# A change to a kernel

A Trainium2 kernel in raw Bass. Each change is traced through the code before it is run; then its result is given, and at the end why.

## The inputs

From the reference program:

~~~python
D_MODEL = 1024
BATCH = 1
SEQ = 256
DEPTH = 2
DEC_BATCH = 8
DEC_SEQ = 8
PAST_LEN = 256
PAGE_SIZE = 128
N_EVEN = (DEPTH + 1) // 2
N_ODD = DEPTH // 2
H_A = 4
DK_A = 128
DV_A = 128
CONV_A = 4
CHUNK_A = 64
QKV_A = H_A * (2 * DK_A + DV_A)
D_B = 512
CONV_B = 3
IN_EVEN = QKV_A + H_A * DV_A + 2 * H_A + 3 * D_B
CAT_EVEN = H_A * DV_A + D_B
H_C = 16
HD_C = 64
BRANCHES = ((128, 1), (512, 4), (2048, 16))
WINDOW_MAX = 2048
BAND_BLK = 128
N_GROUPS = 4
E_PER_GROUP = 8
TOP_K_IN_GROUP = 2
D_EXPERT = 256
EPS = 1e-6
kernel_name = 'hybrid_deltanet_shortconv_dilatedattn_hmoe_step'
~~~

The reference program's inputs, by name, type and shape:

~~~text
x_prompt: float32 [1, 256, 1024]
x_sample: float32 [8, 8, 1024]
state_a_ssm: float32 [1, 8, 4, 128, 128]
state_a_conv: float32 [1, 8, 3, 1536]
state_b_conv: float32 [1, 8, 2, 512]
cache_c_k: float32 [1, 8, 256, 16, 64]
cache_c_v: float32 [1, 8, 256, 16, 64]
c_prompt: float32 [1, 1024]
c_sample: float32 [8, 1024]
w_ada: float32 [2, 1024, 6144]
b_ada: float32 [2, 6144]
norm1: float32 [2, 1024]
norm2: float32 [2, 1024]
norm_f: float32 [1024]
w_in_even: float32 [1, 1024, 3592]
conv_a_w: float32 [1, 4, 1536]
a_log: float32 [1, 4]
dt_bias: float32 [1, 4]
o_gain_a: float32 [1, 128]
conv_b_w: float32 [1, 3, 512]
w_out_even: float32 [1, 1024, 1024]
w_qkv_odd: float32 [1, 1024, 3072]
w_out_odd: float32 [1, 1024, 1024]
w_router_group: float32 [2, 1024, 4]
b_router_group: float32 [2, 4]
w_router_expert: float32 [2, 1024, 32]
b_router_expert: float32 [2, 32]
w_exp_gate: float32 [2, 4, 8, 1024, 256]
w_exp_up: float32 [2, 4, 8, 1024, 256]
w_exp_down: float32 [2, 4, 8, 256, 1024]
~~~

## The kernel

This version passes the check below. Parts that the changes do not touch are left out, as marked.

~~~python
from contextlib import ExitStack
import numpy as np
# ... lines 3 to 8 stand in the diff
AX = mybir.AxisListType
P = 128
D = 1024
C = D // P
NP_, NS, NB = 256, 64, 8
LS = NS // NB
T = NP_ + NS
# ... lines 16 to 23 left out
NG, NE, DE = 4, 8, 256
SLOTS = 128
R = 6
# ... lines 27 to 32 stand in the diff
    i = i[None, :]
    out = {"ident": j == i, "ones": np.ones((P, P)), "upto": j <= i, "after": j > i}
# ... lines 35 to 61 left out
def trunk_program(nc, I, O):
# ... lines 63 to 72 left out
    with ExitStack() as ctx:
        def sb(name, shape, dt=F32):
            return ctx.enter_context(nc.sbuf_tensor(name, shape, dt))
        def sem(name):
            return ctx.enter_context(nc.semaphore(name))
        ring = sb("ring", [P, R, U])
        const = sb("const", [P, NCONST])
        xT = sb("xT", [P, C, T])
        hT = sb("hT", [P, C, T])
        scratch = sb("scratch", [P, C, T])
        rstd = sb("rstd", [P, T])
        mod = sb("mod", [P, 2, 6, C, NCOND])
        gainA = sb("gainA", [P, C, NCOND])
        cols = sb("cols", [P, C, 26])
        condT = sb("condT", [P, C, NCOND])
        small = sb("small", [P, 3, 40])
        flag = sb("flag", [1, 1], I32)
# ... lines 90 to 96 stand in the diff
        modrows = [x[0:NCOND, :].rearrange("p (u n) -> p u n", u=2) for x in
# ... lines 98 to 109 stand in the diff
                    ("qkg", 12 * P), ("XT", 12 * P), ("LT", 12 * P), ("PB", 12 * P), ("vb", 12 * P)])
        AT_AT = 12 * EW + 12 * T + 4 * T + 4 * EW + 4 * T + 4 * T + 8 * T + 12 * P
# ... lines 112 to 122 left out
        kd = scratch[:, :, :].rearrange("p c t -> p (c t)")[:, 0:12 * P].rearrange("p (t h i) -> p t h i", t=3, h=H)
# ... lines 124 to 128 left out
        kTm = arena[:, AT_AT:AT_AT + H * NB * NS].rearrange("p (h b i) -> p h b i", h=H, b=NB)
        ue = arena[0:NS, AT_AT + 2048:AT_AT + 3072].rearrange("p (b v) -> p b v", b=NB)
        convacc = A0["gam"][:, 0:2 * EW].rearrange("p (u e) -> p u e", u=2)
        S0 = tiny[:, :].rearrange("p (h v) -> p h v", h=H)
        rowsA0 = arena[0:28, 20000:20000 + 1536]
        rowsB0 = arena[0:19, 21600:21600 + 512]
        rowsM0 = arena[0:26, 22200:22200 + D]
        xload = arena[:, 23300:23300 + 3 * D].rearrange("p (t d) -> p t d", t=3)
        colsA = sb("colsA", [P, 12, 28])
        colsB = sb("colsB", [P, 4, 19])
        colsO = sb("colsO", [P, 1])
        wab = sb("wab", [P, C, 8])
        dtb = sb("dtb", [P, 2, 4])
        wr = [sb("wr", [P, C, 36]), arena[:, 27200:27200 + C * 36].rearrange("p (c n) -> p c n", c=C)]
        br = [sb("br", [P, 36]), arena[:, 27500:27536]]
        gab = sb("gab", [P, 3, 8])
        gg = sb("gg", [P, 3, 4])
        sc8 = sb("sc8", [P, 3, 16])
        beta = sb("beta", [P, 3, 4])
        nbe = sb("nbe", [P, 3, 4])
        gcols = sb("gcols", [P, 3, 8])
        egc = sb("egc", [P, 3, 8])
        bconv = scratch[:, :, :].rearrange("p c t -> p (c t)")[:, 12 * P:12 * P + 2 * EW].rearrange("p (u e) -> p u e", u=2)
        osq = A0["bx"][:, 0:H * T].rearrange("p (m t) -> p m t", t=T)
        l2col = sb("l2col", [P, 3, 8])
        oncol = sb("oncol", [P, 3, H])
        onehot = sb("onehot", [P, 3, NG])
# ... lines 156 to 159 left out
        A1 = carve([("qkv", 24 * T), ("vtok", 3 * D), ("Kc", 2 * D), ("Vc", 2 * 2 * D), ("KT", C * 256),
                    ("qbd", 2 * QB), ("sc", 2 * 384), ("pr", 2 * 384), ("pT", 2 * 384), ("scS", 2 * T), ("prS", 2 * T),
# ... lines 162 to 164 left out
        ktok = scratch[:, :, :].rearrange("p c t -> p (c t)")[:, 0:2 * D].rearrange("p (u d) -> p u d", u=2)
# ... lines 166 to 169 left out
        scr = A1["sc"].rearrange("p (u j) -> p u j", u=2)
# ... lines 171 to 174 left out
        stat = sb("stat", [P, 2, 8])
        statS = sb("statS", [P, 2, 8])
# ... lines 177 to 193 stand in the diff
        gslot = sb("gslot", [P, NG * NE])
        bank = [ctx.enter_context(nc.psum_tensor(f"bank{i}", [P, 512], F32)) for i in range(NBANK)]
# ... lines 196 to 216 left out
        def ada_turn(part, l, u):
            fills(part, ("turn", l, u), ("dve", ("mod", l, u)))
# ... lines 219 to 436 left out
        unit_of, nunit = {}, 0
# ... lines 438 to 450 left out
        unit_loaded = [sem(f"unit_loaded{i}") for i in range(R)]
# ... lines 452 to 456 left out
        def need_unit(pe, n):
            pe.wait_ge(unit_loaded[n % R], 16 * (n // R + 1))
        def slot(n, width=256):
            return ring[:, n % R, :].rearrange("p (c n) -> p c n", n=width)
# ... lines 461 to 491 left out
        ORDER = {"dve": (dve_results, {n: i for i, n in enumerate(DVE_ORDER)}),
                 "act": (act_results, {n: i for i, n in enumerate(ACT_ORDER)}),
                 "pool": (pool_results, {n: i for i, n in enumerate(POOL_ORDER)})}
        made = {"dve": 0, "act": 0, "pool": 0}
        def after(eng, who, name):
            s, order = ORDER[who]
            eng.wait_ge(s, order[name] + 1)
        def result(who, name, ins):
            s, order = ORDER[who]
            assert order[name] == made[who], (who, name, order[name], made[who])
            made[who] += 1
            ins.then_inc(s, 1)
        def reads(name, *per_tile):
            for m, rs in enumerate(per_tile):
                readers[tile_of[name] + m] = rs if isinstance(rs, list) else [rs]
        for l in range(2):
# ... lines 508 to 510 left out
            reads(f"rt{l}", ("dve", f"rt{l}"))
            reads(f"ht{l}", *[("act", (f"ht{l}", i)) for i in range(6)])
            reads(f"rk{l}", ("dve", f"flag{l}"))
# ... lines 514 to 517 left out
        reads("y", *[("act", ("yt", i)) for i in range(6)])
        def claim(pe, k):
# ... lines 520 to 526 stand in the diff
        for l in range(2):
            for u in range(24):
                unit_tile[ada_unit(l, u)] = tile_of["row", l, u]
            for u in range(4):
                unit_tile[unit_of[f"out{l}"] + u] = tile_of[f"out{l}"] + 2 * u + 1
        for u in range(14):
            unit_tile[unit_of["in"] + u] = tile_of["in", 2 * u + 1]
        for u in range(12):
            unit_tile[unit_of["qkv"] + u] = tile_of["qkv"] + 2 * u + 1
        def wait_slot(sp, n):
            n -= R
            if n < 0:
                return
            if n in unit_tile:
# ... lines 541 to 558 stand in the diff
                             (br[l][:, 0:4], I["b_router_group"][l:l + 1].to_broadcast([P, 4])),
                             (br[l][:, 4:36], I["b_router_expert"][l:l + 1].to_broadcast([P, 32]))):
                eng.dma_start(dst, src).then_inc(s, 16)
        block = ctx.enter_context(nc.Block())
        @block.sync
        def _(sp):
            def load(n, src, width=256):
                wait_slot(sp, n)
# ... lines 567 to 599 stand in the diff
                             (rowsM0[17:18], I["c_prompt"]), (rowsM0[18:26], I["c_sample"])):
                sp.dma_start(dst, src).then_inc(ld_rowsM, 16)
            for l in range(2):
                if l == 0:
                    for u in range(HEAD_UNITS):
                        load(ada_unit(0, u), wide(I["w_ada"][0], 256 * u))
                    for u in range(14):
                        load(unit_of["in"] + u, wide(I["w_in_even"][0], 256 * u if u < 8 else 256 * u + 8))
                    for n in range(HEAD_UNITS, HEAD_UNITS + 24):
                        load(ada_unit(0, n), wide(I["w_ada"][n // 24], 256 * (n % 24)))
                    for u in range(4):
                        load(unit_of["out0"] + u, wide(I["w_out_even"][0], 256 * u))
                else:
                    for u in range(12):
                        load(unit_of["qkv"] + u, wide(I["w_qkv_odd"][0], 256 * u))
                    for u in range(HEAD_UNITS, 24):
                        load(ada_unit(1, u), wide(I["w_ada"][1], 256 * u))
                    for u in range(4):
                        load(unit_of["out1"] + u, wide(I["w_out_odd"][0], 256 * u))
# ... lines 619 to 624 stand in the diff
            exts = ext[:, :, EP:EW].rearrange("p m (b e) -> p m b e", b=NB)
            bxs = bx[:, :, EP:EW].rearrange("p m (b e) -> p m b e", b=NB)
# ... lines 627 to 649 left out
            for src, dst in ((stout[0:3, 0:1536], O["aconv_p"][0, 0]),
# ... lines 651 to 653 left out
                pool.dma_start(dst, src).then_inc(sent, 16)
            after(pool, "dve", ("s", 1))
            pool.dma_start(O["ssm_p"][0, 0].rearrange("h k v -> k h v"), S0).then_inc(sent, 16)
            after(pool, "dve", ("ds", H - 1, 1))
            for h in range(H):
# ... lines 659 to 664 stand in the diff
            def load_cache(b):
# ... lines 666 to 687 left out
            for t, (a, n) in enumerate(TT):
# ... lines 689 to 693 left out
            for b in range(NB):
# ... lines 695 to 702 left out
                if b + 1 < NB:
# ... lines 704 to 709 stand in the diff
                pool.dma_start(dst, ytok[0:n, t, :]).then_inc(sent, 16)
# ... lines 711 to 713 left out
        def _(pe):
            def I_(n):
                return K("ident")[0:n, 0:n]
            def transposes(k, parts):
                claim(pe, k)
                for (a, b), src in parts:
                    ins = pe.transpose(B(k)[0:src.shape[1], a:b], src, I_(src.shape[0]))
# ... lines 721 to 724 left out
            def project_chunk(name, m, k, rhs):
                u = unit_of[name] + m // 2
# ... lines 727 to 729 left out
                for c in range(C):
                    w = slot(u)[:, c, P * (m % 2):P * (m % 2) + P]
                    ins = pe.matmul(B(k)[:, 0:T], w, rhs(c), start=(c == 0), stop=(c == C - 1))
                filled(ins, k)
            def norm_sum(tag, c):
# ... lines 735 to 738 left out
                ins = pe.matmul(B(k)[:, 0:T], K("ones"), scratch[:, c, :], start=(c == 0), stop=(c == C - 1))
# ... lines 740 to 1006 left out
            def router(l):
                k = tile_of[f"rt{l}"]
# ... lines 1009 to 1011 left out
                for t, (a, n) in enumerate(TT):
# ... lines 1013 to 1023 left out
                for t, (a, n) in enumerate(TT):
                    for t2 in range(t + 1):
                        n2 = TT[t2][1]
                        m = K("ones", n2)[:, 0:n] if t2 < t else K("upto", n)[:, 0:n]
                        pe.matmul(B(k)[0:n, 4 * t:4 * t + 4], m, onehot[0:n2, t2, :], start=(t2 == 0), stop=(t2 == t))
# ... lines 1029 to 1041 stand in the diff
                    else:
                        for t, (x, m) in enumerate(TT):
                            ins = pe.matmul(bk[:, :], htok[0:m, t, P * (a - 4):P * (a - 4) + P],
                                            perm[0:m, t, :, :].rearrange("p g s -> p (g s)"),
                                            start=(t == 0), stop=(t == 2))
                    ins.then_inc(S["aux"], 1)
                for g in range(NG):
# ... lines 1049 to 1068 stand in the diff
                                ins = pe.transpose(bank[2][:, 256 * (u % 2) + P * f:256 * (u % 2) + P * f + P],
                                                   hid[:, u % 2, P * f:P * f + P], I_(P))
                            ins.then_inc(S["tr"], 1)
# ... lines 1072 to 1092 stand in the diff
                for m in range(C):
                    n = 8 * i + m
                    if m >= 2 or i:
                        pe.wait_ge(S["scfree"], n - 1)
                    for g in range(NG):
                        ins = pe.matmul(bank[5 + m % 2][:, 0:T], ys[:, g, P * m:P * m + P], permT[:, g, :],
                                        start=(g == 0), stop=(g == NG - 1))
                    ins.then_inc(S["sc"], 1)
            def experts(l):
# ... lines 1102 to 1124 stand in the diff
                norm(f"{l}1")
# ... lines 1126 to 1141 left out
        def _(act):
            steps = [0]
            def link(ins):
                steps[0] += 1
                ins.then_inc(astep, 1)
                act.wait_ge(astep, steps[0])
            act.dma_start(const[:, :], I["masks"]).then_inc(ld_const, 16)
            for t, (a, n) in enumerate(TT):
                src = I["x_prompt"][0, a:a + n] if t < 2 else I["x_sample"].rearrange("b t d -> (b t) d")
                act.dma_start(xload[0:n, t, :], src).then_inc(ld_x, 16)
            for dst, src in ((rowsA0[0:24], I["state_a_conv"][0].rearrange("b j n -> (b j) n")),
# ... lines 1153 to 1155 left out
                act.dma_start(dst, src).then_inc(ld_rows, 16)
# ... lines 1157 to 1163 left out
            def copy(dst, src):
                return act.activation(dst, src, ACT.Copy)
# ... lines 1166 to 1191 left out
                    full(act, tile_of["turn", v // 24, v % 24])
# ... lines 1193 to 1260 left out
                        k = tile_of["P", i[0], t]
# ... lines 1262 to 1277 left out
            def mixer1():
# ... lines 1279 to 1282 left out
                for i in range(6):
# ... lines 1284 to 1288 left out
                    result("act", ("ktok", i), copy(ktok[0:n, i // 2 % 2, 512 * (i % 2):512 * (i % 2) + 512], B(k)[0:n, :]))
                for what, *i in steps_of("mixer1", "act"):
# ... lines 1291 to 1295 left out
                    if what == "aexp":
                        after(act, "dve", ("amax", n))
                        act.activation(prb[:, u, 0:128], scr[:, u, 0:128], ACT.Exp, bias=stat[:, u, 2:3], scale=0.125)
                        result("act", step, act.activation(prb[:, u, 128:384], scr[:, u, 128:384], ACT.Exp,
                                                           bias=stat[:, u, 3:4], scale=0.125))
                    elif what == "apT":
                        k = tile_of["T", n]
                        full(act, k)
                        result("act", step, copy(pT[:, u, :], B(k)[:, 0:384]))
                    elif what == "aout":
                        k = tile_of["O", 2 * n]
                        full(act, k)
                        result("act", step, copy(attnT[:, n, 0:NP_], B(k)[:, 0:NP_]))
                    elif what == "kt":
# ... lines 1310 to 1313 left out
                        result("act", step, copy(KT[:, 2 * i[1]:2 * i[1] + 2, :],
                                                 B(k)[:, :].rearrange("p (c j) -> p c j", c=2)))
                    elif what == "sexp":
                        after(act, "dve", ("smax", n))
                        result("act", step, act.activation(prbS[:, u, 0:T], scrS[:, u, 0:T], ACT.Exp,
                                                           bias=statS[:, u, 2:3], scale=0.125))
                    elif what == "spT":
                        k = tile_of["Ts", n]
# ... lines 1322 to 1349 stand in the diff
                    k = tile_of[f"ht{l}"] + i
                    n = TT[i // 2][1]
                    full(act, k)
                    result("act", (f"ht{l}", i), copy(htok[0:n, i // 2, 512 * (i % 2):512 * (i % 2) + 512], B(k)[0:n, :]))
                after(act, "dve", f"rm{l}")
# ... lines 1355 to 1366 stand in the diff
                    result("act", ("cond",), act.activation(condT[:, :, :], cols[:, :, 17:26], ACT.Silu))
# ... lines 1368 to 1375 left out
            for i in range(6):
# ... lines 1377 to 1379 left out
                result("act", ("yt", i), copy(ytok[0:n, i // 2, 512 * (i % 2):512 * (i % 2) + 512], B(k)[0:n, :]))
        @block.vector
        def _(dve):
            steps = [0]
            def link(ins):
                steps[0] += 1
                ins.then_inc(vstep, 1)
                dve.wait_ge(vstep, steps[0])
            def mul(out, a, b):
                return dve.tensor_tensor(out, a, b, ALU.mult)
            def add(out, a, b):
                return dve.tensor_tensor(out, a, b, ALU.add)
# ... lines 1392 to 1425 left out
                k = tile_of["turn", l, u]
# ... lines 1427 to 1431 left out
            def mixer0():
# ... lines 1433 to 1439 left out
                for what, *i in steps_of("mixer0", "dve"):
# ... lines 1441 to 1499 left out
                    elif what in ("l2r", "onr"):
                        col, src = (l2col, "l2s") if what == "l2r" else (oncol, "ons")
# ... lines 1502 to 1617 left out
                            full(dve, tile_of["ds", h - 1, 1])
# ... lines 1619 to 1623 left out
                        k = tile_of["ds", h, j]
# ... lines 1625 to 1650 left out
                        k = tile_of["S", n]
# ... lines 1652 to 1700 left out
            def router(l):
# ... lines 1702 to 1724 left out
                prod = rt[:, 100:196].rearrange("p (t g e) -> p t g e", t=3, g=NG)
                for t in range(3):
                    ins = mul(prod[:, t], small[:, t, 4:36].rearrange("p (g e) -> p g e", g=NG), b3(onehot[:, t, :], NE))
# ... lines 1728 to 1730 left out
                link(dve.tensor_reduce(el, prod.rearrange("p t g e -> p t e g"), AX.X, ALU.add))
                m1, m2 = rt[:, 296:299], rt[:, 309:312]
                link(first_of(oh1, el, m1, tmp8, topv, 8))
                link(stt(el, oh1, NEG, el, ALU.mult, ALU.add))
                link(first_of(oh2, el, m2, tmp8, topv, 8))
                result("dve", f"rt2{l}", dve.tensor_tensor(rt[:, 300:303], m2, m1, ALU.subtract))
                after(dve, "act", f"re2{l}")
                psum_, r_, w1, w2 = rt[:, 18:21], rt[:, 303:306], rt[:, 24:27], rt[:, 27:30]
                link(dve.tensor_reduce(psum_, v3(60, 4), AX.X, ALU.add))
                link(dve.tensor_scalar(w1, r_, 1.0, None, ALU.add))
# ... lines 1741 to 1745 left out
                link(add(oh1, oh1, oh2))
                for t in range(3):
                    mul(gates[:, t, :].rearrange("p (g e) -> p g e", g=NG),
                        oh1[:, t, :].unsqueeze(1).to_broadcast([P, NG, NE]), b3(onehot[:, t, :], NE))
# ... lines 1750 to 1752 left out
                dve.tensor_scalar(rank[:, 0:2, :], B(k)[:, 0:8].rearrange("p (t n) -> p t n", t=2), 1000.0, None, ALU.add)
                link(dve.tensor_scalar(rank[0:NS, 2, :], B(k)[0:NS, 8:12], 1000.0, None, ALU.add))
                link(mul(rank[:, :, :], rank[:, :, :], onehot[:, :, :]))
                dve.tensor_scalar(rank[:, :, :], rank[:, :, :], -1001.0, None, ALU.add)
                link(dve.tensor_reduce(rt[0:1, 30:31], B(k)[0:1, 16:20], AX.X, ALU.max))
                result("dve", f"flag{l}", dve.tensor_scalar(flag[:, :], rt[0:1, 30:31], SLOTS + 0.5, None, ALU.is_gt))
            def expert_pass(l, S, i, first, link):
                if not first:
                    link(dve.tensor_scalar(rank[:, :, :], rank[:, :, :], -float(SLOTS), None, ALU.add))
                for t in range(3):
# ... lines 1763 to 1790 stand in the diff
                    tmp, ins = residual(l, m, ps, 5)
                    ins.then_inc(S["scfree"], 1)
                    dve.wait_ge(S["scfree"], 8 * i + m + 1)
                    ins = add(xT[:, m, NP_:T], xT[:, m, NP_:T], tmp)
                link(ins)
            def experts(l):
                expert_pass(l, moe, l, True, link)
                S = more[l]
                v = dve.value_load(flag[:, :], min_val=0, max_val=1)
                with dve.If(v >= 1):
# ... lines 1801 to 1805 left out
                    for i in range(2):
                        expert_pass(l, S, i, False, link2)
                result("dve", f"x{l}2", dve.tensor_copy(stat[:, 0, 0:1], xT[:, C - 1, T - 1:T]))
# ... lines 1809 to 1858 left out
    ins = {name: nc.dram_tensor(f"in_{name}_dram", a.shape, _mybir.dt.from_np(a.dtype), kind="ExternalInput").ap()
           for name, a in given.items()}
# ... lines 1861 to 1865 left out
~~~

## The check

Each version is built for the chip and then run in the instruction-level simulator with its race detector on. The run must end, and the outputs must be finite and agree with the reference within bounds. A version can fail by a data race, a semaphore race, a deadlock, NaN or inf, wrong values, a read of memory that it has not written, or a refusal by the build. The simulator fills memory that was never written with NaN and refuses most reads of bytes that still belong to an earlier tile. The race detector takes semaphore waits and drains, with what follows from them, as order. Queue order serves between TensorE's matmuls and transposes, except in the row-tile case below; on another engine it does not order a compute instruction's write after an earlier compute instruction's read, whatever the distance. It also counts as data races, when nothing orders them, two engines on one PSUM bank and 32-partition quadrant, reads included; two matmuls from different row tiles of one tiling mode into one bank and quadrant; and two Pool instructions in which different Q7 cores both read or both write the same 16 partitions, the cores being counted from each operand's start partition. A wait on an engine's compute instruction covers its earlier compute instructions. Most reads of SBUF or PSUM bytes last written under another tensor's name are refused, padding included.

## Change 1, to the kernel above

~~~diff
--- before.py
+++ after.py
@@ -3,6 +3,7 @@
 import concourse.bass as bass
 from concourse import mybir
 F32 = mybir.dt.float32
+F32R = mybir.dt.float32r
 I32 = mybir.dt.int32
 ALU = mybir.AluOpType
 ACT = mybir.ActivationFunctionType
@@ -27,6 +28,11 @@
 U = 2048
 NEG = -1e30
 NBANK = 8
+STREAM = [(0, 0), (0, 1), (1, 0), (1, 1), (0, 2), (2, 0), (2, 1), (1, 2), (3, 0), (3, 1), (2, 2), (3, 2)]
+HALVES = 2 * len(STREAM)
+NH = 3
+PASS_HALVES = HALVES * NG * NE // 4
+AT_HALF = {(u, w): 2 * p for p, (u, w) in enumerate(STREAM)}
 def constants():
     i = np.arange(P)
     j = i[:, None]
@@ -90,7 +96,17 @@
         gates = sb("gates", [P, 3, NG * NE])
         tiny = sb("tiny", [P, 512])
         ARENA = 28080
-        arena = sb("arena", [P, ARENA])
+        with nc.sbuf_tensor("arena", [P, ARENA], F32) as arena:
+            pass
+        BEFORE_PARTS = 11648
+        sb("below_parts", [P, BEFORE_PARTS])
+        hgh = sb("hgh", [P, C, NG * SLOTS], F32R)
+        hgl = sb("hgl", [P, C, NG * SLOTS], F32R)
+        hidTh = sb("hidTh", [P, 2, 2, SLOTS], F32R)
+        hidTl = sb("hidTl", [P, 2, 2, SLOTS], F32R)
+        wh = sb("wh", [P, NH, U // 2], F32R)
+        wl = sb("wl", [P, NH, U // 2], F32R)
+        sb("above_parts", [P, ARENA - BEFORE_PARTS - 2 * C * NG * SLOTS - 2 * 2 * 2 * SLOTS - NH * U])
         def K(name, rows=P):
             a, b = at[name]
             return const[0:rows, a:b]
@@ -98,12 +114,12 @@
                    (hT[:, :, :].rearrange("p c t -> p (c t)")[:, 2048:2560], tiny[:, :])]
         def modrow(l, u):
             return modrows[l == 1 and u >= HEAD_UNITS][:, u % 2, :]
-        def carve(spec, base=0):
+        def carve(spec, base=0, limit=ARENA):
             out, n = {}, base
             for name, size in spec:
                 out[name] = arena[:, n:n + size]
                 n += size
-            assert n <= ARENA, n
+            assert n <= limit, n
             return out
         A0 = carve([("ext", 12 * EW), ("cT", 12 * T), ("z", 4 * T), ("bx", 4 * EW), ("bg", 4 * T),
                     ("cg", 4 * T), ("cat", 8 * T), ("gam", 12 * P), ("AT", 12 * P), ("X", 12 * P),
@@ -177,17 +193,14 @@
         def KA(name):
             a, b = aat[name]
             return A1["msk"][:, a:b]
-        AM = carve([("htok", 3 * D), ("hg", C * NG * SLOTS), ("perm", 3 * NG * SLOTS), ("permT", NG * T),
-                    ("ys", NG * D), ("sg", 2 * DE), ("hid", 2 * DE), ("hidT", 2 * DE), ("ring2", 3 * U), ("rt", 600)])
+        AM = carve([("htok", 3 * D), ("perm", 3 * NG * SLOTS), ("permT", NG * T),
+                    ("ys", NG * D), ("sg", 2 * DE), ("hid", 2 * DE), ("rt", 600)], limit=BEFORE_PARTS)
         htok = AM["htok"].rearrange("p (t d) -> p t d", t=3)
-        hg = AM["hg"].rearrange("p (c s) -> p c s", c=C)
         perm = AM["perm"].rearrange("p (t g s) -> p t g s", t=3, g=NG)
         permT = AM["permT"].rearrange("p (g t) -> p g t", g=NG)
         ys = AM["ys"].rearrange("p (g d) -> p g d", g=NG)
         sg = AM["sg"].rearrange("p (u f) -> p u f", u=2)
         hid = AM["hid"].rearrange("p (u f) -> p u f", u=2)
-        hidT = AM["hidT"].rearrange("p (u f s) -> p u f s", u=2, f=2)
-        ring2 = AM["ring2"].rearrange("p (u n) -> p u n", u=3)
         rt = AM["rt"]
         ytok = AM["htok"].rearrange("p (t d) -> p t d", t=3)
         rank = sb("rank", [P, 3, NG])
@@ -520,7 +533,8 @@
             if k >= NBANK:
                 for who, name in readers[k - NBANK]:
                     after(pe, who, name)
-        PASS = ("perm", "aux", "auxfree", "gsl", "gu", "silu", "hid", "tr", "hidT", "down", "yadd", "sc", "scfree")
+        PASS = ("perm", "aux", "auxfree", "hghi", "hglo", "gsl", "hi", "lo", "used", "silu", "hid", "tr", "hidhi",
+                "hidlo", "ysz", "yadd", "sc", "scfree")
         moe = {k: sem(f"moe_{k}") for k in PASS}
         more = [{k: sem(f"more{l}_{k}") for k in PASS + ("wl0", "wl1", "wl2", "step")} for l in range(2)]
         unit_tile = {}
@@ -541,18 +555,18 @@
                 full(sp, unit_tile[n])
                 return
             l = 0 if n < unit_of["qkv"] else 1
-            wait_expert(sp, 32 * l + (n - unit_of[f"moe{l}"]) // 3, (n - unit_of[f"moe{l}"]) % 3)
-        def wait_expert(sp, k, w):
-            if w < 2:
-                sp.wait_ge(moe["gu"], 2 * k + w + 1)
-            else:
-                sp.wait_ge(moe["down"], k + 1)
+            sp.wait_ge(moe["lo"], PASS_HALVES * l + 2 * (n - unit_of[f"moe{l}"]) + 2)
         gate_v = I["w_exp_gate"].rearrange("l g e (c p) f -> (l g e) p c f", p=P)
         up_v = I["w_exp_up"].rearrange("l g e (c p) f -> (l g e) p c f", p=P)
         down_v = I["w_exp_down"].rearrange("l g e (f p) d -> (l g e) p f d", p=P)
         expert_views = [(gate_v, 256), (up_v, 256), (down_v, D)]
         def wide(w, a):
             return w.rearrange("(c p) n -> p c n", p=P)[:, :, a:a + 256]
+        def expert_unit(S, l, i, p):
+            if S is moe:
+                n = unit_of[f"moe{l}"] + p
+                return ring[:, n % R, :], unit_loaded[n % R], 16 * (n // R + 1), 16 * (len(STREAM) // R)
+            return ring[:, p % 3, :], S[f"wl{p % 3}"], 16 * (4 * 8 * i + p // 3 + 1), 16 * 4
         def load_router(eng, l, s):
             for dst, src in ((wr[l][:, :, 0:4], I["w_router_group"][l].rearrange("(c p) n -> p c n", p=P)),
                              (wr[l][:, :, 4:36], I["w_router_expert"][l].rearrange("(c p) n -> p c n", p=P)),
@@ -567,33 +581,34 @@
                 sp.dma_start(slot(n, width), src).then_inc(unit_loaded[n % R], 16)
             def load_experts(l):
                 base = unit_of[f"moe{l}"]
-                for n in range(12):
-                    view, width = expert_views[n % 3]
-                    load(base + n, view[NG * NE * l + n // 3], width)
+                for p, (u, w) in enumerate(STREAM):
+                    view, width = expert_views[w]
+                    load(base + p, view[NG * NE * l + u], width)
                 with sp.Fori(1, NG * NE // 4) as q:
-                    for n in range(12):
-                        view, width = expert_views[n % 3]
-                        wait_expert(sp, 4 * q + (32 * l + (n - R) // 3), (n - R) % 3)
-                        src = view[bass.ds(4 * q + (NG * NE * l + n // 3), 1)].rearrange("a p c f -> p (a c) f")
-                        sp.dma_start(slot(base + n, width), src).then_inc(unit_loaded[(base + n) % R], 16)
+                    for p, (u, w) in enumerate(STREAM):
+                        view, width = expert_views[w]
+                        sp.wait_ge(moe["lo"], HALVES * q + (PASS_HALVES * l + 2 * (p - R) + 2))
+                        src = view[bass.ds(4 * q + (NG * NE * l + u), 1)].rearrange("a p c f -> p (a c) f")
+                        sp.dma_start(slot(base + p, width), src).then_inc(unit_loaded[(base + p) % R], 16)
                 after(sp, "dve", f"flag{l}")
                 S = more[l]
                 v = sp.value_load(flag[:, :], min_val=0, max_val=1)
                 with sp.If(v >= 1):
+                    sp.wait_ge(moe["lo"], PASS_HALVES * (l + 1))
                     for i in range(2):
                         if i == 0:
-                            for w, (view, width) in enumerate(expert_views):
-                                sp.dma_start(ring2[:, w, :].rearrange("p (c n) -> p c n", n=width),
-                                             view[NG * NE * l]).then_inc(S[f"wl{w}"], 16)
-                        with sp.Fori(1 - i, NG * NE) as e:
-                            for w, (view, width) in enumerate(expert_views):
-                                if w < 2:
-                                    sp.wait_ge(S["gu"], 2 * e + (64 * i + w - 1))
-                                else:
-                                    sp.wait_ge(S["down"], e + 32 * i)
-                                src = view[bass.ds(e + NG * NE * l, 1)].rearrange("a p c f -> p (a c) f")
-                                sp.dma_start(ring2[:, w, :].rearrange("p (c n) -> p c n", n=width), src)\
-                                  .then_inc(S[f"wl{w}"], 16)
+                            for p, (u, w) in enumerate(STREAM):
+                                view, width = expert_views[w]
+                                if p >= 3:
+                                    sp.wait_ge(S["lo"], 2 * (p - 3) + 2)
+                                sp.dma_start(slot(p % 3, width), view[NG * NE * l + u]).then_inc(S[f"wl{p % 3}"], 16)
+                        with sp.Fori(1 - i, NG * NE // 4) as q:
+                            for p, (u, w) in enumerate(STREAM):
+                                view, width = expert_views[w]
+                                sp.wait_ge(S["lo"], HALVES * q + (PASS_HALVES * i + 2 * (p - 3) + 2))
+                                src = view[bass.ds(4 * q + (NG * NE * l + u), 1)].rearrange("a p c f -> p (a c) f")
+                                sp.dma_start(slot(p % 3, width), src).then_inc(S[f"wl{p % 3}"], 16)
+                    sp.wait_ge(S["lo"], 2 * PASS_HALVES)
             for dst, src in ((rowsM0[0:2], I["norm1"]), (rowsM0[2:4], I["norm2"]),
                              (rowsM0[4:5], I["norm_f"].rearrange("(a d) -> a d", a=1)),
                              (rowsM0[5:17], I["b_ada"].rearrange("l (j d) -> (l j) d", d=D)),
@@ -619,6 +634,26 @@
                 load_experts(l)
         @block.gpsimd
         def _(pool):
+            def expert_pass(S, i):
+                pool.wait_ge(S["perm"], i + 1)
+                pool.memset(AM["ys"], 0.0).then_inc(S["ysz"], 1)
+                pool.wait_ge(S["ysz"], i + 1)
+                if i == 0:
+                    pool.memset(statS[:, 0, 7:8], 0.0).then_inc(S["yadd"], 1)
+                for g in range(NG):
+                    with pool.Fori(0, 2) as j:
+                        pool.wait_ge(S["used"], HALVES * j + (NH + PASS_HALVES * i + HALVES * 2 * g + HALVES))
+                        pool.tensor_tensor(ys[:, g, 0:512], ys[:, g, 0:512], bank[3][:, :], ALU.add)
+                        pool.tensor_tensor(ys[:, g, 512:1024], ys[:, g, 512:1024], bank[4][:, :], ALU.add)\
+                            .then_inc(S["yadd"], 1)
+                        pool.wait_ge(S["yadd"], j + (8 * i + 2 * g + 2))
+            def expert_sums(l):
+                expert_pass(moe, l)
+                after(pool, "dve", f"flag{l}")
+                v = pool.value_load(flag[:, :], min_val=0, max_val=1)
+                with pool.If(v >= 1):
+                    for i in range(2):
+                        expert_pass(more[l], i)
             pool.memset(ext[:, :, 0:HIST], 0.0)
             pool.memset(bx[:, :, 0:HIST], 0.0)
             after(pool, "dve", ("cols", 2))
@@ -659,6 +694,7 @@
                 pool.dma_start(O["ssm_s"][0, :, h].rearrange("b k v -> k b v"), states[:, :, h, :]).then_inc(sent, 16)
             pool.wait_ge(sent, 16 * 9)
             result("pool", "mixer0", pool.memset(stat[:, 0, 7:8], 0.0))
+            expert_sums(0)
             after(pool, "dve", "x02")
             pool.dma_start(A1["msk"], I["amasks"]).then_inc(ld_amask, 16)
             load_router(pool, 1, ld_router1)
@@ -704,6 +740,7 @@
                     load_cache(b + 1)
             pool.wait_ge(sent, 16 * 14)
             result("pool", "mixer1", pool.memset(stat[:, 1, 7:8], 0.0))
+            expert_sums(1)
             for t, (a, n) in enumerate(TT):
                 after(pool, "act", ("yt", 2 * t + 1))
                 dst = O["y_p"][0, a:a + n] if t < 2 else O["y_s"].rearrange("b t d -> (b t) d")
@@ -1029,13 +1066,14 @@
                 for t, (a, n) in enumerate(TT):
                     ins = pe.matmul(B(k)[:, 16:20], K("ones", n), onehot[0:n, t, :], start=(t == 0), stop=(t == 2))
                 filled(ins, k)
-            def expert_pass(S, i, units_at, unit_wait):
+            def expert_pass(S, i):
                 pe.wait_ge(S["perm"], i + 1)
                 for a in range(12):
-                    n = 12 * i + a
                     bk = bank[5 + a % 2]
-                    if n >= 2:
-                        pe.wait_ge(S["auxfree"], n - 1)
+                    if a in (2, 3, 4, 5):
+                        pe.wait_ge(S["auxfree"], 4 * i + a - 1)
+                    elif a >= 6:
+                        pe.wait_ge(S["hglo"], 8 * i + a - 5)
                     if a < 4:
                         for t, (x, m) in enumerate(TT):
                             ins = pe.transpose(bk[:, x:x + m], perm[0:m, t, a, :], I_(m))
@@ -1049,20 +1087,30 @@
                     for t, (x, m) in enumerate(TT):
                         ins = pe.matmul(bank[7][:, NE * g:NE * g + NE], perm[0:m, t, g, :],
                                         gates[0:m, t, NE * g:NE * g + NE], start=(t == 0), stop=(t == 2))
+                        if g == 0 and t == 0 and i == 0:
+                            ins.then_inc(S["used"], NH)
                 ins.then_inc(S["gsl"], 1)
-                pe.wait_ge(S["auxfree"], 12 * i + 12)
+                pe.wait_ge(S["hglo"], 8 * i + 8)
                 for g in range(NG):
                     with pe.Fori(0, 2) as j:
+                        def three(out, a, b, start, stop):
+                            pe.matmul(out, a[0], b[0], start=start, stop=False)
+                            pe.matmul(out, a[0], b[1], start=False, stop=False)
+                            return pe.matmul(out, a[1], b[0], start=False, stop=stop)
+                        def half_ready(h):
+                            pe.wait_ge(S["lo"], HALVES * j + (PASS_HALVES * i + HALVES * 2 * g + h + 1))
+                            return wh[:, h % NH, :], wl[:, h % NH, :]
                         def gate_up(u, w):
-                            k0 = 32 * i + 8 * g + u
                             if w == 0:
-                                pe.wait_ge(S["hid"], 4 * j + (k0 + 1))
-                            unit_wait(g, u, w, j)
-                            wt = units_at(g, u, w)
-                            for c in range(C):
-                                ins = pe.matmul(bank[u % 2 + 5 * w][:, 0:256], hg[:, c, P * g:P * g + P],
-                                                wt[:, c, :], start=(c == 0), stop=(c == C - 1))
-                            ins.then_inc(S["gu"], 1)
+                                pe.wait_ge(S["hid"], 4 * j + (32 * i + 8 * g + u + 1))
+                            for q in range(2):
+                                parts = half_ready(AT_HALF[u, w] + q)
+                                for c in range(C // 2):
+                                    cc = C // 2 * q + c
+                                    ins = three(bank[u % 2 + 5 * w][:, 0:256],
+                                                [x[:, cc, P * g:P * g + P] for x in (hgh, hgl)],
+                                                [x[:, 256 * c:256 * c + 256] for x in parts], cc == 0, cc == C - 1)
+                                ins.then_inc(S["used"], 1)
                         def turn(u):
                             pe.wait_ge(S["hid"], 4 * j + (32 * i + 8 * g + u + 3))
                             for f in range(2):
@@ -1072,21 +1120,21 @@
                         def down(u):
                             if u == 0:
                                 pe.wait_ge(S["yadd"], j + (8 * i + 2 * g + 1))
-                            pe.wait_ge(S["hidT"], 4 * j + (32 * i + 8 * g + u + 1))
-                            unit_wait(g, u, 2, j)
-                            wt = units_at(g, u, 2)
-                            for d in range(2):
-                                for f in range(2):
-                                    ins = pe.matmul(bank[3 + d][:, :], hidT[:, u % 2, f, :], wt[:, f, 512 * d:512 * d + 512],
-                                                    start=(u == 0 and f == 0), stop=(u == 3 and f == 1))
-                            ins.then_inc(S["down"], 1)
-                        gate_up(0, 0)
-                        gate_up(0, 1)
-                        for u in range(1, 4):
+                            pe.wait_ge(S["hidlo"], 4 * j + (32 * i + 8 * g + u + 1))
+                            for f in range(2):
+                                parts = half_ready(AT_HALF[u, 2] + f)
+                                for d in range(2):
+                                    ins = three(bank[3 + d][:, :], [x[:, u % 2, f, :] for x in (hidTh, hidTl)],
+                                                [x[:, 512 * d:512 * d + 512] for x in parts],
+                                                u == 0 and f == 0, u == 3 and f == 1)
+                                ins.then_inc(S["used"], 1)
+                        for u in range(4):
                             gate_up(u, 0)
-                            turn(u - 1)
+                            if u:
+                                turn(u - 1)
                             gate_up(u, 1)
-                            down(u - 1)
+                            if u:
+                                down(u - 1)
                         turn(3)
                         down(3)
                 pe.wait_ge(S["yadd"], 8 * i + 9)
@@ -1102,23 +1150,12 @@
                 k = tile_of[f"rk{l}"] + 1
                 for b in range(NBANK):
                     claim(pe, k + b)
-                base = unit_of[f"moe{l}"]
-                def at_(g, u, w):
-                    return slot(base + 24 * g + 3 * u + w, D if w == 2 else 256)
-                def wait(g, u, w, j):
-                    n = base + 24 * g + 3 * u + w
-                    pe.wait_ge(unit_loaded[n % R], 16 * (12 // R) * j + 16 * (n // R + 1))
-                expert_pass(moe, l, at_, wait)
-                S = more[l]
+                expert_pass(moe, l)
                 after(pe, "dve", f"flag{l}")
                 v = pe.value_load(flag[:, :], min_val=0, max_val=1)
                 with pe.If(v >= 1):
                     for i in range(2):
-                        def at2(g, u, w):
-                            return ring2[:, w, :].rearrange("p (c n) -> p c n", n=D if w == 2 else 256)
-                        def wait2(g, u, w, j, i=i):
-                            pe.wait_ge(S[f"wl{w}"], 64 * j + 16 * (32 * i + 8 * g + u + 1))
-                        expert_pass(S, i, at2, wait2)
+                        expert_pass(more[l], i)
                 after(pe, "dve", f"x{l}2")
             head()
             for l in range(2):
@@ -1322,28 +1359,39 @@
                         full(act, k)
                         copy(pTS[:, u, 0:256], B(k)[:, 0:256])
                         result("act", step, copy(pTS[0:NS, u, 256:384], B(k)[0:NS, 256:384]))
-            def expert_pass(S, i):
+            def expert_pass(S, l, i):
                 for a in range(12):
                     act.wait_ge(S["aux"], 12 * i + a + 1)
                     src = bank[5 + a % 2]
                     if a < 4:
-                        ins = copy(permT[:, a, :], src[:, 0:T])
+                        copy(permT[:, a, :], src[:, 0:T]).then_inc(S["auxfree"], 1)
                     else:
-                        ins = copy(hg[:, a - 4, :], src[:, :])
-                    ins.then_inc(S["auxfree"], 1)
+                        copy(hgh[:, a - 4, :], src[:, :]).then_inc(S["hghi"], 1)
                 for g in range(NG):
                     with act.Fori(0, 2) as j:
+                        k0 = 32 * i + 8 * g
+                        h0 = PASS_HALVES * i + HALVES * 2 * g
+                        def split(h):
+                            unit, loaded, first, step = expert_unit(S, l, i, h // 2)
+                            if h % 2 == 0:
+                                act.wait_ge(loaded, step * j + (first + step * 2 * g))
+                            act.wait_ge(S["used"], HALVES * j + (h0 + h + 1))
+                            copy(wh[:, h % NH, :], unit[:, U // 2 * (h % 2):U // 2 * (h % 2) + U // 2])\
+                                .then_inc(S["hi"], 1)
                         def silu(u):
-                            act.wait_ge(S["gu"], 8 * j + (2 * (32 * i + 8 * g + u) + 1))
+                            act.wait_ge(S["used"], HALVES * j + (NH + h0 + AT_HALF[u, 0] + 2))
                             act.activation(sg[:, u % 2, :], bank[u % 2][:, 0:256], ACT.Silu).then_inc(S["silu"], 1)
                         def turn(u):
-                            act.wait_ge(S["tr"], 4 * j + (32 * i + 8 * g + u + 1))
-                            copy(hidT[:, u % 2, :, :].rearrange("p f s -> p (f s)"),
-                                 bank[2][:, 256 * (u % 2):256 * (u % 2) + 256]).then_inc(S["hidT"], 1)
-                        silu(0)
-                        for u in range(1, 4):
-                            silu(u)
-                            turn(u - 1)
+                            act.wait_ge(S["tr"], 4 * j + (k0 + u + 1))
+                            copy(hidTh[:, u % 2, :, :].rearrange("p f s -> p (f s)"),
+                                 bank[2][:, 256 * (u % 2):256 * (u % 2) + 256]).then_inc(S["hidhi"], 1)
+                        for h in range(HALVES):
+                            for u in range(4):
+                                if h == AT_HALF[u, 0] + 2 + NH:
+                                    silu(u)
+                                if h == AT_HALF[u, 0] + 2 + NH and u:
+                                    turn(u - 1)
+                            split(h)
                         turn(3)
             def experts(l):
                 for i in range(6):
@@ -1355,12 +1403,12 @@
                 result("act", f"re{l}", act.activation(rt[:, 60:72], rt[:, 48:60], ACT.Exp))
                 after(act, "dve", f"rt2{l}")
                 result("act", f"re2{l}", act.activation(rt[:, 303:306], rt[:, 300:303], ACT.Exp))
-                expert_pass(moe, l)
+                expert_pass(moe, l, l)
                 after(act, "dve", f"flag{l}")
                 v = act.value_load(flag[:, :], min_val=0, max_val=1)
                 with act.If(v >= 1):
                     for i in range(2):
-                        expert_pass(more[l], i)
+                        expert_pass(more[l], l, i)
             for what, *i in steps_of("head", "act"):
                 if what == "cond":
                     after(act, "dve", ("cols", 0))
@@ -1763,28 +1811,46 @@
                     ins = dve.tensor_tensor(perm[:, t, :, :], K("iota").unsqueeze(1).to_broadcast([P, NG, SLOTS]),
                                             b3(rank[:, t, :], SLOTS), ALU.is_equal)
                 ins.then_inc(S["perm"], 1)
-                link(dve.memset(AM["ys"], 0.0))
+                for c in range(C):
+                    dve.wait_ge(S["hghi"], 8 * i + c + 1)
+                    dve.tensor_tensor(hgl[:, c, :], bank[5 + c % 2][:, :], hgh[:, c, :].bitcast(F32), ALU.subtract)\
+                        .then_inc(S["hglo"], 1)
                 dve.wait_ge(S["gsl"], i + 1)
                 ins = dve.tensor_copy(gslot[:, :], bank[7][:, 0:NG * NE])
                 if i == 0:
                     ins.then_inc(S["hid"], 2)
                     dve.wait_ge(S["hid"], 2)
-                    dve.memset(stat[:, 0, 6:7], 0.0).then_inc(S["yadd"], 1)
                 else:
                     link(ins)
                 for g in range(NG):
                     with dve.Fori(0, 2) as j:
-                        for u in range(4):
-                            k0 = 32 * i + 8 * g + u
-                            dve.wait_ge(S["silu"], 4 * j + (k0 + 1))
-                            dve.wait_ge(S["gu"], 8 * j + 2 * (k0 + 1))
+                        k0 = 32 * i + 8 * g
+                        h0 = PASS_HALVES * i + HALVES * 2 * g
+                        def split(h):
+                            unit = expert_unit(S, l, i, h // 2)[0]
+                            dve.wait_ge(S["hi"], HALVES * j + (h0 + h + 1))
+                            dve.tensor_tensor(wl[:, h % NH, :], unit[:, U // 2 * (h % 2):U // 2 * (h % 2) + U // 2],
+                                              wh[:, h % NH, :].bitcast(F32), ALU.subtract).then_inc(S["lo"], 1)
+                        def gated(u):
+                            dve.wait_ge(S["silu"], 4 * j + (k0 + u + 1))
+                            dve.wait_ge(S["used"], HALVES * j + (NH + h0 + AT_HALF[u, 1] + 2))
                             gate = gslot[:, bass.ds(4 * j + (8 * g + u), 1)]
                             stt(hid[:, u % 2, :], sg[:, u % 2, :], gate, bank[5 + u % 2][:, 0:256], ALU.mult, ALU.mult)\
                                 .then_inc(S["hid"], 1)
-                        dve.wait_ge(S["down"], 4 * j + (32 * i + 8 * g + 4))
-                        dve.wait_ge(S["yadd"], j + (8 * i + 2 * g + 1))
-                        add(ys[:, g, 0:512], ys[:, g, 0:512], bank[3][:, :])
-                        add(ys[:, g, 512:1024], ys[:, g, 512:1024], bank[4][:, :]).then_inc(S["yadd"], 1)
+                        def turn(u):
+                            dve.wait_ge(S["hidhi"], 4 * j + (k0 + u + 1))
+                            dve.tensor_tensor(hidTl[:, u % 2, :, :].rearrange("p f s -> p (f s)"),
+                                              bank[2][:, 256 * (u % 2):256 * (u % 2) + 256],
+                                              hidTh[:, u % 2, :, :].rearrange("p f s -> p (f s)").bitcast(F32),
+                                              ALU.subtract).then_inc(S["hidlo"], 1)
+                        for h in range(HALVES):
+                            for u in range(4):
+                                if h == AT_HALF[u, 0] + 2 + NH and u:
+                                    turn(u - 1)
+                                if h == AT_HALF[u, 1] + 2 + NH:
+                                    gated(u)
+                            split(h)
+                        turn(3)
                 for m in range(C):
                     dve.wait_ge(S["sc"], 8 * i + m + 1)
                     ps = bank[5 + m % 2]
~~~

### Trace

1. Diff by hunk, no judgement.
 - Header: `F32R`; constants `STREAM`, `HALVES`, `NH`, `PASS_HALVES`, `AT_HALF`.
 - SBUF: `arena` is allocated and released at once; `below_parts`, `hgh`, `hgl`, `hidTh`, `hidTl`, `wh`, `wl`, `above_parts` take its range. `carve` gets a `limit`; `AM` loses `hg`, `hidT`, `ring2`.
 - Semaphores: `gu`, `down`, `hidT` go; `hghi`, `hglo`, `hi`, `lo`, `used`, `hidhi`, `hidlo`, `ysz` come.
 - SP: unit reuse now waits on `lo`; the overflow path loads into `ring` slots 0 to 2.
 - Pool: new `expert_pass`, `expert_sums`, which zero `ys` and add banks 3 and 4 into it.
 - PE: expert matmuls become three products of fp32r parts.
 - ACT: writes the high parts (`hgh`, `wh`, `hidTh`).
 - DVE: writes the low parts (`hgl`, `wl`, `hidTl`) and loses the `ys` memset and adds.

2. Does the layout fit the old range? In 4-byte elements: 11648 below; `hgh` and `hgl` 2*8*512 = 8192; hidden parts 1024; `wh` and `wl` 3*2048 = 6144. The sum is 27008, and `above_parts` is 28080-27008 = 1072, so the total is 28080 again. `AM` is 3072 + 1536 + 1280 + 4096 + 512 + 512 + 600 = 11608, under the limit 11648. The space closes.

3. Do `STREAM` and the PE order agree? PE runs gate_up(0,0), (0,1), (1,0), turn 0, (1,1), down 0, (2,0), turn 1, (2,1), down 1, (3,0), turn 2, (3,1), down 2, turn 3, down 3. Dropping the turns leaves exactly the `STREAM` list. `HALVES` is 24 and `PASS_HALVES` is 24*32/4 = 192. Since 24 % 3 = 0, `h % NH` names the same slot in each trip.

4. Can a part slot be overwritten early? PE first adds `NH` = 3 to `used`, then 1 per half. ACT waits `used >= HALVES*j + (h0 + h + 1)` before `wh`. For h = 3 that is 4 = 3 + 1, so half 0 is used. For h = 12 it is 13, so half 9 is used. For h = 23 of the last trip (g = 3, j = 1, i = 0) it is 24 + 144 + 24 = 192, so half index 188 is used, the previous holder of that slot. DVE writes `wl` after `hi`, which follows that same wait, and PE reads after `lo`. This closes.

5. Can the raw unit be reloaded early? SP waits `moe["lo"]` at 24*q + 192*l + 2*(p-6) + 2. For q = 1, p = 0 this is 14, meaning halves 0 to 13 and so units 0 to 6 have been split; slot reuse needs unit 12-6 = 6. ACT's read of it precedes `hi`, which DVE waited on before `lo`. The overflow path uses p-3 against three slots: q = 1, p = 0 gives 24-6+2 = 20, units 0 to 9, where unit 9 is the previous owner of slot 0. This closes too.

6. Do ACT, DVE and PE block each other? Silu trips sit before splits 5, 9, 15 and 21. At h = 5, silu(0) wants `used` 5, halves 0 and 1, already split. DVE gated(0) before split 7 wants 3 + 2 + 2 = 7, halves 0 to 3. ACT turn(0) before split 9 needs PE turn(0), which follows halves 4 and 5 and `hid` of gated(0); all were supplied. Down 0 uses halves 8 and 9, after `hidlo` from DVE turn(0) before split 9. At the end, gated(3) before split 23 wants `used` 3 + 18 + 2 = 23, halves 0 to 19; half 19 is split earlier. No cycle shows here.

7. Are the auxiliary banks guarded? For a = 2 to 5, PE waits `auxfree` 4*i + a - 1: 1, 2, 3, 4. For a = 6 it waits `hglo` 1, the DVE reader of a = 4 in bank 5; for a = 11 it waits 6, the reader of a = 9 in bank 6. DVE reads the bank only after `hghi`, so ACT and DVE do not read it together. Closed for these banks.

8. The new Pool code. The lines are `pool.tensor_tensor(ys[:, g, 0:512], ys[:, g, 0:512], bank[3][:, :], ALU.add)` and the same with `bank[4]`. Is each operand legal for the engine? `ys` is a view of `AM["ys"]`, in SBUF. `bank` is built by `ctx.enter_context(nc.psum_tensor(f"bank{i}", [P, 512], F32))`, so `bank[3]` and `bank[4]` are PSUM. The Trainium skill, on its page "PSUM — Partial Sum Buffer", states that GpSimd can neither read nor write PSUM, and that a GpSimd operation with a PSUM operand fails the compiler back end's verifier. The engine is named explicitly as `pool`, the parameter of the function under `@block.gpsimd`, so nothing can route the add elsewhere.

9. Could these instructions be absent from the build? `expert_sums(0)` is called unconditionally after `result("pool", "mixer0", ...)`, and it calls `expert_pass(moe, l)` outside any `If`. `pool.Fori(0, 2)` emits its body whatever the data. The instruction is therefore in the program handed to the build for both layers.

10. Would the synchronisation around it otherwise hold? Pool waits `used` at 24*j + 3 + 192*i + 48*g + 24, which for g = 0, j = 0 is 27: all 24 halves consumed. `yadd` starts at 1 from Pool's memset on i = 0; PE's first down waits 8*i + 2*g + 1 = 1, and after the first add Pool waits 2. At g = 3, j = 1 it reaches 9, the value of PE's `pe.wait_ge(S["yadd"], 8 * i + 9)`. Order is sound, but waits give Pool no port to PSUM.

11. Other operands. DVE subtracts take at most one PSUM input (`bank[5 + c % 2]`, or `bank[2]`), with the fp32r part read from SBUF as F32. ACT reads PSUM and writes SBUF. `three` uses fp32r on both sides and writes F32 banks. The Trainium skill gives no objection to these on the printed lines.

12. Weighing. The counts, slots and bank guards traced above agree. The one fault is the PSUM operand on Pool, certain on every schedule and independent of data. It is met when the kernel is built, before any simulated instruction could expose another fault. The forecast is a refusal by the build over `bank[3]` as an input of `pool.tensor_tensor`.

Verdict before the run: the build refuses it (chance of passing: 2 in 100).

### Result

The version was refused by the build.

~~~text
ValueError: I-899 (InstTensorTensor): ins[1], tensor 'bank3', is in PSUM, which the Pool engine (nc.gpsimd) cannot read or write, and the compiler refuses it. Issue this instruction on nc.vector or nc.scalar, or give it a tensor in SBUF
  line 635, in trunk_program: @block.gpsimd
  line 697, in _: expert_sums(0)
  line 651, in expert_sums: expert_pass(moe, l)
  line 646, in expert_pass: pool.tensor_tensor(ys[:, g, 0:512], ys[:, g, 0:512], bank[3][:, :], ALU.add)
~~~

## Trying a fix

Steps 8 to 10 of the trace found this fault: `ins[1]`, `bank3`, is the PSUM operand of the Pool `tensor_tensor`. The adjacent `bank[4]` add has the same fault. Both adds must move to DVE with their `used` and `yadd` waits, while Pool keeps the `ys` memset and DVE waits for it through `ysz`.

~~~diff
--- before.py
+++ after.py
@@ -641,11 +641,4 @@
                 if i == 0:
                     pool.memset(statS[:, 0, 7:8], 0.0).then_inc(S["yadd"], 1)
-                for g in range(NG):
-                    with pool.Fori(0, 2) as j:
-                        pool.wait_ge(S["used"], HALVES * j + (NH + PASS_HALVES * i + HALVES * 2 * g + HALVES))
-                        pool.tensor_tensor(ys[:, g, 0:512], ys[:, g, 0:512], bank[3][:, :], ALU.add)
-                        pool.tensor_tensor(ys[:, g, 512:1024], ys[:, g, 512:1024], bank[4][:, :], ALU.add)\
-                            .then_inc(S["yadd"], 1)
-                        pool.wait_ge(S["yadd"], j + (8 * i + 2 * g + 2))
             def expert_sums(l):
                 expert_pass(moe, l)
@@ -1817,4 +1810,5 @@
                         .then_inc(S["hglo"], 1)
                 dve.wait_ge(S["gsl"], i + 1)
+                dve.wait_ge(S["ysz"], i + 1)
                 ins = dve.tensor_copy(gslot[:, :], bank[7][:, 0:NG * NE])
                 if i == 0:
@@ -1852,4 +1846,8 @@
                             split(h)
                         turn(3)
+                        dve.wait_ge(S["used"], HALVES * j + (NH + h0 + HALVES))
+                        dve.wait_ge(S["yadd"], j + (8 * i + 2 * g + 1))
+                        add(ys[:, g, 0:512], ys[:, g, 0:512], bank[3][:, :])
+                        add(ys[:, g, 512:1024], ys[:, g, 512:1024], bank[4][:, :]).then_inc(S["yadd"], 1)
                 for m in range(C):
                     dve.wait_ge(S["sc"], 8 * i + m + 1)
~~~

Each DVE add has one PSUM input. It follows `turn(3)` and all splits of the trip, so PE can finish `down(3)` and bring `used` to 27 in the first trip. `yadd` runs from Pool's 1 to 9 as before, and Pool zeroes `ys` after `perm`, with no wait on DVE's later work. No cycle appears. The remaining risk is a fault that the refusal hid, in the aliased arena, the fp32r operands or left-out lines. Chance of passing: 77 in 100.

The patched version passed the check.

The pass confirms that the moved adds and the `ysz` wait satisfy the check; the patched version was not run on a chip. The patch cures the fault but returns the sums to DVE, where they stood before the change; Pool keeps only the zeroing of `ys` and the first step of `yadd`. "Both adds must move to DVE" is too strong: the message also allows `nc.scalar` or an SBUF tensor, such as an ACT copy of the banks. No run tested the `ysz` wait alone.

## Why change 1 failed

The deciding rule is the one on the Trainium skill's page on PSUM, which the build enforces: Pool has no access to PSUM, and no wait supplies it. Before the change the sums stood in the vector block as `add(ys[:, g, 0:512], ys[:, g, 0:512], bank[3][:, :])`, on an engine that may read PSUM with one such tensor input.

On a chip. The build refuses this version, so no program exists and nothing reaches a chip.

The trace in hindsight. The forecast was right, and for the real cause. Step 8 decided it, and step 9 showed that the instruction is always emitted. The patched version keeps the layout, the stream order and the split waits of steps 2 to 7, so its pass supports them there; in the refused version they were not run.

To carry over. When a change puts an instruction on Pool, trace every operand, input or output, back to its allocation: any view of a PSUM tensor is refused, however well the waits order it.
